# A change to a kernel

A Trainium2 kernel in raw Bass. Each change is traced through the code before it is run; then its result is given, and at the end why.

## The inputs

From the reference program:

~~~python
D_MODEL = 1024
BATCH = 1
SEQ = 256
DEPTH = 1
DEC_BATCH = 1
DEC_SEQ = 64
PAST_LEN = 512
CHUNK = 64
EPS = 1e-6
D_S5 = 512
S5_GROUP = 16
S5_GROUPS = D_S5 // S5_GROUP
S5_STATE = 64
ML_HEADS = 4
ML_HEAD_DIM = 128
D_ML = ML_HEADS * ML_HEAD_DIM
N_EXPERTS = 32
TOP_K = 4
D_FF = 1024
SWIGLU_LIMIT = 7.0
SWIGLU_ALPHA = 1.702
MOE_BLOCK = 128
D_IN = D_S5 + 4 * D_ML + 2 * ML_HEADS + 2 * D_MODEL
kernel_name = 'hybrid_s5_mlstm_moe_stream_step'
~~~

The reference program's inputs, by name, type and shape:

~~~text
x_prompt: float32 [1, 256, 1024]
x_sample: float32 [1, 64, 1024]
state_s5_re: float32 [1, 1, 32, 64]
state_s5_im: float32 [1, 1, 32, 64]
state_ml_C: float32 [1, 1, 4, 128, 128]
state_ml_n: float32 [1, 1, 4, 128]
state_ml_m: float32 [1, 1, 4]
norm_mix: float32 [1, 1024]
w_in: float32 [1, 1024, 4616]
b_ig: float32 [1, 4]
b_fg: float32 [1, 4]
s5_a_re: float32 [1, 32, 64]
s5_a_im: float32 [1, 32, 64]
s5_log_dt: float32 [1, 32]
s5_b_re: float32 [1, 32, 64, 16]
s5_b_im: float32 [1, 32, 64, 16]
s5_c_re: float32 [1, 32, 16, 64]
s5_c_im: float32 [1, 32, 16, 64]
s5_d: float32 [1, 512]
w_s5_glu: float32 [1, 512, 2048]
ml_gn: float32 [1, 512]
w_ml_out: float32 [1, 512, 1024]
w_out: float32 [1, 1024, 1024]
norm_moe: float32 [1, 1024]
w_router: float32 [1, 1024, 32]
b_router: float32 [1, 32]
w_gate_up: float32 [1, 32, 1024, 2048]
b_gate_up: float32 [1, 32, 2048]
w_down: float32 [1, 32, 1024, 1024]
b_down: float32 [1, 32, 1024]
norm_final: float32 [1024]
~~~

## The kernel

This version passes the check below. Parts that the changes do not touch are left out, as marked.

~~~python
from contextlib import ExitStack
import numpy as np
import concourse.bass as bass
from concourse import mybir
P = 128
ALU = mybir.AluOpType
ACT = mybir.ActivationFunctionType
AX_X = mybir.AxisListType.X
F32 = mybir.dt.float32
BF16 = mybir.dt.bfloat16
I32 = mybir.dt.int32
U32 = mybir.dt.uint32
D = 1024
DK = D // P
TP, TS = 256, 64
T = TP + TS
TILES = [(0, 128), (128, 128), (256, 64)]
# ... lines 18 to 23 left out
NE, TOPK, FF = 32, 4, 1024
FK = FF // P
SLOT = 64
MAXB = -(-T // SLOT)
# ... lines 28 to 38 left out
C_ID, C_TRI, C_ONE, C_SLOT, C_EXP = 0, 128, 256, 384, 512
# ... lines 40 to 68 left out
        at = C_PAIR + (h % 2) * P + CH * (h // 2)
# ... lines 70 to 74 left out
def hybrid_stream_step(nc, a, out):
    with ExitStack() as ctx:
# ... lines 77 to 79 left out
        def S(name):
            if name not in sems:
                sems[name] = ctx.enter_context(nc.semaphore(name))
            return sems[name]
        class Order:
            def __init__(self, eng, name):
                self.eng, self.sem, self.count = eng, S(name), 0
            def start(self, ins):
                self.count += 1
                ins.then_inc(self.sem, 1)
            def wait(self):
                self.eng.wait_ge(self.sem, self.count)
            def __call__(self, ins):
                self.start(ins)
                self.wait()
        FIRST = CHUNKS * WIDE
        big = sb("big", [P, FIRST + 3 * DK * T + 4 * T])
        ring, after = big[:, 0:FIRST], big[:, FIRST:]
        m2 = sb("m2", [P, 12288])
        acc = sb("acc", [P, 3, D])
# ... lines 100 to 103 left out
        st = sb("st", [P, 24])
# ... lines 105 to 107 left out
        cum = sb("cum", [1, NE + 1], I32)
        cumf = sb("cumf", [1, 4, NE + 1])
        psum = ctx.enter_context(nc.psum_tensor("psum", [P, 8, 512], F32))
        PJ = [psum[:, 0], psum[:, 1], psum[:, 4], psum[:, 5]]
        GB, UB, DB, HB, XB, PTB, CB = 0, 1, 2, 3, 4, 5, 6
        XT = (2, 6, 4)
        LAST = (CB, GB, DB)
        ident = cst[:, C_ID:C_ID + P]
        ones = cst[:, C_ONE:C_ONE + P]
        def flat(t):
            n = len(t.shape)
            if n == 2:
                return t[:, :]
            names = " ".join("abcde"[:n - 1])
            return t.rearrange(f"p {names} -> p ({names})")
        def cut(ap, *dims):
            names = "abcde"[:len(dims)]
            return ap.rearrange(f"p ({' '.join(names)}) -> p {' '.join(names)}", **dict(zip(names, dims)))
# ... lines 126 to 193 left out
        osb = w.take(512)
# ... lines 195 to 197 left out
        pt = w.take(T)
# ... lines 199 to 205 left out
        square2 = cut(m2[:, 0:3 * D], 3, D)
        bd3 = cut(w.take(D // 2).bitcast(BF16), 1, D)[0:3 * NE, 0]
        nfb = nmb
# ... lines 209 to 307 left out
        def _(sp):
            for i, (t0, n) in enumerate(TILES):
                sp.dma_start(acc[0:n, i, :], x_rows[i]).then_inc(S(f"x_landed{i}"), 16)
# ... lines 311 to 314 left out
            for g, dmas in enumerate(groups):
# ... lines 316 to 344 left out
                if g == 23:
# ... lines 346 to 348 left out
                    for i, (t0, n) in enumerate(TILES):
                        sp.dma_start(acc[0:n, i, :], x_rows[i]).then_inc(S("res_landed"), 16)
# ... lines 351 to 364 left out
            sp.dma_start(nfb, a["norm_final"].rearrange("(a d) -> a d", a=1).to_broadcast([P, D])).then_inc(S("nfb_landed"), 16)
# ... lines 366 to 387 left out
            for i, (t0, n) in enumerate(TILES):
                sp.wait_ge(S("y_ready"), i + 1)
                sp.dma_start(y_rows[i], acc[0:n, i, :]).then_inc(S("y_stored"), 16)
            sp.wait_ge(S("y_stored"), 48)
        @block.tensor
        def _(pe):
# ... lines 394 to 421 left out
            def group_used(j, n=1):
                pe.wait_ge(S("pj_done"), j + 1)
                pe.sem_inc(S("group_used"), n)
# ... lines 425 to 429 left out
            def gate_part(_):
                pe.wait_ge(S("wg_landed"), 32)
                for r in range(2):
                    for q in range(4):
                        mm = pe.matmul(psum[32 * q:32 * q + 32, 5, 0:T], wg[:, 4 * r + q, :], xnT[:, 4 * r + q, :],
                                       start=(r == 0), stop=(r == 1), skip_group_check=True)
# ... lines 436 to 446 left out
            def c_matrix(_):
                pe.wait_ge(S("cpad_ready"), 1)
                pe.wait_ge(S("setup_read"), SETUP_B)
                for k in range(2):
                    for q in range(4):
                        mm = turn(psum[:, 6 + k, q * P:(q + 1) * P], flat(cpad[:, k, q]), P)
                mm.then_inc(S("setup_turned"), 1)
            def b_matrix(_):
                pe.wait_ge(S("bpad_ready"), 1)
                for k in range(2):
                    for q in range(4):
                        mm = turn(psum[:, 6 + k, q * P:(q + 1) * P], flat(bpad[:, k, 4 * q:4 * q + 4]), P)
                mm.then_inc(S("setup_turned"), 1)
            def row_columns(_):
                pe.wait_ge(S("rows_ready"), 1)
                for n, k in enumerate((R_WI, R_WE, R_M)):
                    for c in range(NC):
                        for hp in range(2):
                            o = (n * NC + c) * 2
                            pe.matmul(psum[half(hp), 5, o:o + 2], by_chunk(k)[:, c, :], ident[0:H, 2 * hp:2 * hp + 2],
                                      start=True, stop=True, skip_group_check=True)
                for h in range(H):
                    mm = pe.matmul(psum[:, 5, DEC_AT + h * NC:DEC_AT + (h + 1) * NC], head(h, P), by_chunk(R_WI)[:, :, CH - 1],
                                   start=True, stop=True, skip_group_check=True)
                mm.then_inc(S("cols_mm"), 1)
            def decay_matrix(a_):
# ... lines 473 to 475 left out
                pe.matmul(psum[:, 6 + a_, 0:T], cst2[0:H, c:c + P], rows[R_AL], start=True, stop=False, skip_group_check=True)
                for c in range(NC):
                    for hp in range(2):
                        mm = pe.matmul(psum[half(hp), 6 + a_, c * CH:(c + 1) * CH], by_chunk(R_A)[:, c, :], head(2 * hp + a_, CH),
                                       start=False, stop=(c == NC - 1), skip_group_check=True)
                mm.then_inc(S("dm_done"), 1)
            def s5_in(j):
# ... lines 483 to 488 left out
                for k, u in enumerate((uT, uT2)):
                    s = slice(32 * ((j + 2 * k) % 4), 32 * ((j + 2 * k) % 4) + 32)
                    mm = pe.matmul(psum[:, 2 + k, 0:T], btz[s, k, t, :], u[s, t, :], start=True, stop=True)
                mm.then_inc(S("bu_done"), 1)
            def s5_out(t):
# ... lines 494 to 497 left out
                for k in range(2):
                    for q in range(4):
                        mm = pe.matmul(psum[32 * q:32 * q + 32, 4, 0:T], ctt[:, k, t, 32 * q:32 * q + 32],
                                       hh[:, (4 * t + q) % HH, k, :], start=(k == 0), stop=(k == 1), skip_group_check=True)
                mm.then_inc(S("y_done"), 1)
            def natural(n):
# ... lines 504 to 508 left out
                for i, c in enumerate(range(2 * n, min(2 * n + 2, NC))):
                    for a_ in range(2):
                        for hp in range(2):
                            mm = pe.matmul(psum[half(hp), 6 + n % 2, (2 * i + a_) * HD:(2 * i + a_ + 1) * HD],
                                           kT[:, 2 * hp + a_, c * CH:(c + 1) * CH], ident, start=True, stop=True, skip_group_check=True)
                mm.then_inc(S("nat_done"), 1)
            def scores(a_):
                if a_ == 0:
                    pe.wait_ge(S("nat_read"), 3)
                for c in range(NC):
                    for hp in range(2):
                        mm = pe.matmul(psum[half(hp), 6 + a_, c * CH:(c + 1) * CH], kT[:, 2 * hp + a_, c * CH:(c + 1) * CH],
                                       qT[:, 2 * hp + a_, c * CH:(c + 1) * CH], start=True, stop=True, skip_group_check=True)
                mm.then_inc(S("sc_done"), 1)
            def cols(a_):
                return slice(a_ * (HD + 1), (a_ + 1) * (HD + 1))
            def chunk(c):
                if c > 0:
# ... lines 527 to 530 left out
                    for a_ in range(2):
                        for hp in range(2):
                            h = 2 * hp + a_
                            mm = pe.matmul(psum[half(hp), 4, cols(a_)], qT[:, h, c * CH:(c + 1) * CH], state[:, h, :],
                                           start=True, stop=True, skip_group_check=True)
# ... lines 536 to 541 left out
                for a_ in range(2):
                    for hp in range(2):
                        mm = pe.matmul(psum[:, 6 + hp, cols(a_)], kn[half(hp), c, a_, :], vw[half(hp), a_, :],
                                       start=True, stop=True, skip_group_check=True)
# ... lines 546 to 551 left out
                for a_ in range(2):
                    for hp in range(2):
                        mm = pe.matmul(psum[half(hp), 2 + hp, cols(a_)], wt[half(hp), a_, c, :], vn[half(hp), c, a_, :],
                                       start=True, stop=True, skip_group_check=True)
# ... lines 556 to 581 left out
            for i, (t0, n) in enumerate(TILES):
# ... lines 583 to 626 left out
            for g in range(G_OUT, G_OUT + 4):
                pe.wait_ge(S(f"slot_landed{g % 3}"), landed[g])
                for i, (t0, n) in enumerate(TILES):
                    pe.wait_ge(S(f"pj_free{j % 2}"), last_read(j))
                    for k in range(DK):
                        mm = pe.matmul(bank(j)[0:n, 0:256], gS[:, k, t0:t0 + n], cut(wr[:, g % 3], DK, 256)[:, k, :],
# ... lines 633 to 636 left out
            def rows_turned(i):
                t0, n = TILES[i]
# ... lines 639 to 642 left out
            def logits(i):
                t0, n = TILES[i]
                pe.wait_ge(S("xmT_ready"), i + 1)
                for k in range(DK):
                    for at in range(0, P, n):
                        mm = pe.matmul(psum[at:at + n, i, 0:NE], xnT[:, k, t0:t0 + n], wrt[:, 2 * (k % 4) + k // 4, :],
                                       start=(k == 0), stop=(k == DK - 1), skip_group_check=True)
# ... lines 650 to 657 left out
            for i, (t0, n) in enumerate(TILES):
                pe.wait_ge(S("mask_ready"), i + 1)
                for b in range(i + 1):
                    nb = TILES[b][1]
                    before = cst[0:nb, C_TRI:C_TRI + n] if b == i else ones[0:nb, 0:n]
                    for at in range(0, P, n):
                        pe.matmul(psum[at:at + n, 4, i * NE:(i + 1) * NE], before, msk[0:nb, b, :],
                                  start=(b == 0), stop=(b == i), skip_group_check=True)
            for b in range(3):
                nb = TILES[b][1]
                mm = pe.matmul(psum[0:1, 3, 0:NE], ones[0:nb, 0:1], msk[0:nb, b, :], start=(b == 0), stop=(b == 2))
            mm.then_inc(S("ranks"), 1)
            def gather(g):
                pe.wait_ge(S("p_ready"), g + 1)
                for k in range(DK):
                    for n, (q, i) in enumerate(PARTS):
                        mm = pe.matmul(psum[:, XB, k * SLOT:(k + 1) * SLOT], parts[:, q, i, k * P:(k + 1) * P], pb[:, i, :],
                                       start=(n == 0), stop=(n == len(PARTS) - 1))
                mm.then_inc(S("gathered"), 1)
            def combine(g, i):
                t0, n = TILES[i]
# ... lines 679 to 681 left out
                pe.wait_ge(S("added"), 6 * g + (2 * i + 2))
                pe.sem_inc(S("combine_go"), 1)
                for hf in range(2):
                    s64 = slice(SLOT * hf, SLOT * hf + SLOT)
                    mm = pe.matmul(psum[0:n, CB + hf, :], pt[s64, t0:t0 + n], osb[s64, :], start=True, stop=True)
                mm.then_inc(S("combined"), 1)
# ... lines 688 to 694 left out
            def expert(turn_, r):
                e = turn_ * TURN + r
                first = pe.value_load(cum[0:1, bass.ds(e, 1)], min_val=0, max_val=NE * MAXB)
                end = pe.value_load(cum[0:1, bass.ds(e + 1, 1)], min_val=1, max_val=NE * MAXB)
                with pe.Fori(first, end) as g:
                    pe.wait_ge(S("gu_read"), 2 * g + 2)
                    pe.wait_ge(S("xe_ready"), g + 1)
                    for c in range(GU_CHUNKS):
                        pe.wait_ge(S(f"w_landed{slot(r, c)}"), 16 * loads(turn_, r, c))
                        for k in range(2):
                            for gu in range(2):
                                for hf in range(2):
                                    base = slot(r, c) * WIDE + k * CHUNK + gu * FF + hf * 512
                                    mm = pe.matmul(psum[SLOT * hf:SLOT * hf + SLOT, GB + gu, :], xeT[:, GU_CHUNKS * k + c, :], big[:, base:base + 512],
                                                   start=(c + k == 0), stop=(c == GU_CHUNKS - 1 and k == 1), skip_group_check=True)
                                if c == GU_CHUNKS - 1 and k == 1 and gu == 0:
                                    mm.then_inc(S("gate_done"), 1)
                            if c == GU_CHUNKS - 1 and k == 0:
                                pe.wait_ge(S("csel_ready"), g + 1)
                                for gu in range(2):
                                    for hf in range(2):
                                        base = gu * FF + hf * 512
                                        pe.matmul(psum[SLOT * hf:SLOT * hf + SLOT, GB + gu, :], csel, bgu3[0:3 * NE, base:base + 512],
                                                  start=False, stop=False, skip_group_check=True)
# ... lines 719 to 722 left out
                    for i, (t0, n) in enumerate(TILES):
                        mm = turn(psum[:, PTB, t0:t0 + n], pw[0:n, i, :], n)
# ... lines 725 to 732 left out
                    for hf in range(2):
                        mm = pe.matmul(psum[SLOT * hf:SLOT * hf + SLOT, DB, :], csel, bd3[:, hf * 512:(hf + 1) * 512],
                                       start=True, stop=False, skip_group_check=True)
                    mm.then_inc(S("csel_used"), 1)
                    for c in range(DN_CHUNKS):
                        k_down = slot(r, GU_CHUNKS + c)
                        pe.wait_ge(S(f"w_landed{k_down}"), 16 * loads(turn_, r, GU_CHUNKS + c))
                        for m in range(4):
                            if c == 0 and m == 0:
                                pe.wait_ge(S("lo_ready"), g + 2)
                            if c == 0 and m == 2:
                                pe.wait_ge(S("hi_copied"), g + 2)
                            for hf in range(2):
                                base = k_down * WIDE + m * D + hf * 512
                                mm = pe.matmul(psum[SLOT * hf:SLOT * hf + SLOT, DB, :], hT[:, m, c, :], big[:, base:base + 512],
                                               start=False, stop=(c == DN_CHUNKS - 1 and m == 3), skip_group_check=True)
                        mm.then_inc(S("chunks_used"), 1)
            with pe.Fori(0, NE // TURN) as turn_:
# ... lines 751 to 765 stand in the diff
            def deviation(i, n, k):
                act.wait_ge(S("ss"), 3 * k + i + 1)
                nc.scalar.activation(st[0:n, 6 + i:7 + i], st[0:n, i:i + 1], ACT.Sqrt, bias=st[0:n, 13:14], scale=1.0 / D).then_inc(S("rms"), 1)
            nc.scalar.preload_act_table(ACT.Sqrt)
            for i, (t0, n) in enumerate(TILES):
                act.wait_ge(S(f"x_landed{i}"), 16)
                nc.scalar.activation(xn[0:n, i, :], acc[0:n, i, :], ACT.Square, accum_out=st[0:n, i:i + 1]).then_inc(S("ss"), 1)
                if i == 0:
                    act.wait_ge(S("eps_set"), 1)
                deviation(i, n, 0)
            act.wait_ge(S("prm_landed"), 80)
            nc.scalar.activation(prm[:, LDT, 2:4], prm[:, LDT, 0:2], ACT.Exp).then_inc(S("factors"), 1)
# ... lines 778 to 785 left out
            def publish(j, name):
                act.wait_ge(S("pj_free0"), j // 2 + 1)
                act.wait_ge(S("pj_free1"), (j + 1) // 2)
                act.sem_inc(S(name), 1)
# ... lines 790 to 792 left out
            def gate_sum(_):
# ... lines 794 to 797 left out
                act.sem_inc(S("gate_rows"), 1)
# ... lines 799 to 802 left out
            def sines(q):
                js = slice(4 * q, 4 * q + 4)
# ... lines 805 to 807 left out
                sine(sn[:, js, TP:T], sn[:, js, 0:TS], ACT.Sin, scale=2 * PI_IN).then_inc(S("sines"), 1)
                act.wait_ge(S("sines"), 5 * q + 2)
                sine(ct[:, js, TP:T], ct[:, js, 0:TS], ACT.Sin, bias=quarter, scale=-2 * PI_IN).then_inc(S("sines"), 1)
# ... lines 811 to 813 left out
            def state_in(_):
                act.wait_ge(S("setup_turned"), SETUP_STATE)
                do(nc.scalar.copy(cn0[:, :, 0:HD], cut(psum[:, 6, :], H, HD)))
                nc.scalar.copy(cn0[:, :, HD], psum[:, 7, 0:H]).then_inc(S("setup_read"), 1)
            def c_matrix(_):
                act.wait_ge(S("setup_turned"), SETUP_C)
                do(nc.scalar.copy(flat(ctt[:, 0]), psum[:, 6, :]))
                nc.scalar.mul(flat(ctt[:, 1]), psum[:, 7, :], -1.0).then_inc(S("setup_read"), 1)
            def b_matrix(_):
                act.wait_ge(S("setup_turned"), SETUP_B)
                do(nc.scalar.copy(flat(btz[:, 0]), psum[:, 6, :]))
                do(nc.scalar.copy(flat(btz[64:128, 1]), psum[0:64, 7, :]))
                do(nc.scalar.copy(flat(btz[0:64, 1]), psum[64:128, 7, :]))
                act.sem_inc(S("setup_read"), 1)
# ... lines 828 to 831 left out
            def row_columns(_):
                act.wait_ge(S("cols_mm"), 1)
                do(nc.scalar.copy(wcol[:, 0:2], cut(psum[:, 5, 0:2 * NC * 2], 2, NC, 2)))
                do(nc.scalar.activation(wcol[:, 2], cut(psum[:, 5, 2 * NC * 2:3 * NC * 2], NC, 2), ACT.Exp, scale=-1.0))
                nc.scalar.copy(flat(dec), psum[:, 5, DEC_AT:DEC_AT + H * NC]).then_inc(S("cols_ready"), 1)
# ... lines 837 to 839 left out
            def natural(n):
                act.wait_ge(S("nat_done"), n + 1)
                c1 = min(2 * n + 2, NC)
                nc.scalar.copy(kn[:, 2 * n:c1], cut(psum[:, 6 + n % 2, 0:(c1 - 2 * n) * 2 * HD], c1 - 2 * n, 2, HD)).then_inc(S("nat_read"), 1)
# ... lines 844 to 846 left out
            def states_out(s):
                act.wait_ge(S("co_done"), s + 1)
                nc.scalar.copy(flat(stage[s][0]), psum[:, 6, :]).then_inc(S("co_read"), 1)
# ... lines 850 to 856 left out
            def s5_last(j):
                act.wait_ge(S("h_ready"), j + 1)
                last = hh[:, j % HH, :, TP - 1:T:TS]
                nc.scalar.copy(fin[:, :, j].rearrange("p (w r) -> p r w", w=2), last).then_inc(S("fin_ready"), 1)
            def s5_out_states(_):
                act.wait_ge(S("finT"), 1)
                do(nc.scalar.copy(stage5, cut(psum[0:NJ, 2, :], 4, P)))
                for n, o in enumerate((2, 3, 7, 8)):
# ... lines 865 to 869 left out
            for j in range(T_GLU):
# ... lines 871 to 879 left out
                elif j < 16:
                    c0, n = ((0, 2), (2, 1), (3, 1), (4, 1))[j - 12]
                    act.wait_ge(S("pj_done"), j + 1)
                    nc.scalar.copy(vn[:, c0:c0 + n, :, 0:HD], cut(bank(j)[:, 0:n * 2 * HD], n, 2, HD)).then_inc(S(f"pj_free{j % 2}"), 1)
# ... lines 884 to 929 left out
            for q in range(3):
                r32 = slice(q * NE, (q + 1) * NE)
                nc.scalar.copy(sel[r32], ident[r32, r32][:, :, None].to_broadcast([NE, NE, SLOT])).then_inc(S("sel_ready"), 1)
# ... lines 933 to 937 left out
            def root_table():
                do(nc.scalar.activation(st[0:1, 12:13], ones[0:1, 0:1], ACT.Sqrt))
            root_table()
            def root(i):
                n = TILES[i][1]
                act.wait_ge(S("x1_ready"), i + 1)
                nc.scalar.activation(rest[0:n, i, :], acc[0:n, i, :], ACT.Square, accum_out=st[0:n, i:i + 1]).then_inc(S("ss"), 1)
                deviation(i, n, 1)
            root(0)
            for i, (t0, n) in enumerate(TILES):
# ... lines 948 to 954 left out
            middle(2, TS)
            for i, (t0, n) in enumerate(TILES):
                act.wait_ge(S("top_ready"), i + 1)
                _, t8, _, f8 = top[i]
                nc.scalar.activation(f8[:, 4:8], t8[:, 0:4], ACT.Exp, bias=f8[:, 8:9], accum_out=f8[:, 9:10]).then_inc(S("top_exp"), 1)
            act.wait_ge(S("cum_ready"), 1)
            nc.scalar.preload_act_table(ACT.Sigmoid)
            with act.Fori(0, NE) as e:
                first = act.value_load(cum[0:1, bass.ds(e, 1)], min_val=0, max_val=NE * MAXB)
                end = act.value_load(cum[0:1, bass.ds(e + 1, 1)], min_val=1, max_val=NE * MAXB)
                with act.Fori(first, end) as g:
                    act.wait_ge(S("gu_read"), 2 * g + 3)
                    nc.scalar.activation(sg, gm, ACT.Sigmoid, scale=ALPHA).then_inc(S("sg_ready"), 1)
                    act.wait_ge(S("turned"), 2 * g + 1)
                    nc.scalar.activation(flat(hT[:, 0:2]), psum[:, HB, 0:2 * P], ACT.Copy).then_inc(S("lo_ready"), 1)
                    act.wait_ge(S("chunks_used"), CHUNKS * g + 2 * CHUNKS)
                    act.wait_ge(S("combined"), 3 * g + 3)
# ... lines 972 to 979 stand in the diff
        def _(pool):
# ... lines 981 to 986 stand in the diff
                for par in range(2):
                    c = C_PAR - C_KEEP + par
                    do(nc.gpsimd.tensor_scalar(cpad[:, k, :, par, :], cnat[:, k], cst2[:, c:c + 1], None, ALU.mult))
            pool.sem_inc(S("cpad_ready"), 1)
            pool.wait_ge(S("xnT_ready"), 3)
            nc.gpsimd.memset(vn[:, :, :, HD:HD + 1], 1.0).then_inc(S("vn_ones"), 1)
            def s5_in(j):
                b, o = j % 2, j % HH
                C, Sn = ct[:, j, :], sn[:, j, :]
                if j % 4 == 0:
                    pool.wait_ge(S("sines"), 5 * (j // 4 + 1))
                pool.wait_ge(S("g_ready"), j + 1)
# ... lines 999 to 1007 left out
                tt(hh[:, o, 1, :], hh[:, o, 1, :], ptmp[:, 1, :], ALU.add).then_inc(S("h_ready"), 1)
# ... lines 1009 to 1029 left out
            pool.sem_inc(S("zeros_set"), 1)
            for name, n in (("cur_set", 1), ("added", 2), ("gu_read", 2), ("lo_ready", 1), ("hi_copied", 1), ("gathered", 1),
                            ("pt_done", 1), ("pool_pw", 3), ("csel_used", 1), ("chunks_used", CHUNKS)):
                pool.sem_inc(S(name), n)
            pool.wait_ge(S("ss"), 6)
            pool.wait_ge(S("group_used"), 28)
            do(nc.gpsimd.memset(pt, 0.0))
            pool.sem_inc(S("osb_ready"), 1)
            pool.sem_inc(S("pt_ready"), 1)
            pool.wait_ge(S("cum_ready"), 1)
            with pool.Fori(0, NE) as e:
                first = pool.value_load(cum[0:1, bass.ds(e, 1)], min_val=0, max_val=NE * MAXB)
                end = pool.value_load(cum[0:1, bass.ds(e + 1, 1)], min_val=1, max_val=NE * MAXB)
                pool.wait_ge(S("cur_set"), first + e + 1)
                pool.sem_inc(S("pool_go"), 1)
                nc.gpsimd.tensor_copy(cur[:, 0:3], tab[:, bass.ds(e, 1), 0:3].rearrange("p a b -> p (a b)")).then_inc(S("cur_set"), 1)
                with pool.Fori(first, end) as g:
# ... lines 1047 to 1049 left out
                    pool.sem_inc(S("pool_go"), 1)
                    for i in range(3):
                        ts(pb[:, i, :], cst[:, C_SLOT:C_SLOT + SLOT], cur[:, i:i + 1], None, ALU.is_equal).then_inc(S("pool_p"), 1)
                    pool.wait_ge(S("pool_p"), 3 * g + 3)
                    pool.sem_inc(S("p_ready"), 1)
                    pool.wait_ge(S("sel_ready"), 3)
                    pool.wait_ge(S("csel_used"), g + 1)
                    pool.sem_inc(S("pool_go"), 1)
# ... lines 1058 to 1060 left out
                    pool.sem_inc(S("pool_go"), 1)
# ... lines 1062 to 1064 left out
                    pool.sem_inc(S("pool_go"), 1)
# ... lines 1066 to 1069 left out
                    pool.sem_inc(S("pw_ready"), 1)
                    ts(cur[:, 0:3], cur[:, 0:3], float(SLOT), None, ALU.subtract).then_inc(S("cur_set"), 1)
            pool.sem_inc(S("p_ready"), 1)
        @block.vector
        def _(dve):
            v = nc.vector
            do = Order(dve, "dve_order")
            def inverse_rms(i, n, k):
                dve.wait_ge(S("rms"), 3 * k + i + 1)
                do(v.reciprocal(st[0:n, 9 + i:10 + i], st[0:n, 6 + i:7 + i]))
                return st[0:n, 9 + i:10 + i]
            def scaled(i):
                n = TILES[i][1]
                inv = inverse_rms(i, n, 0)
                v.tensor_scalar(xn[0:n, i, :], acc[0:n, i, :], inv, None, ALU.mult).then_inc(S("xn_ready"), 1)
            v.memset(st[:, 13:14], EPS).then_inc(S("eps_set"), 1)
# ... lines 1086 to 1090 left out
            for i, (t0, n) in enumerate(TILES):
# ... lines 1092 to 1094 left out
                src = cut(flat(psum[:, 2 + 2 * i:4 + 2 * i, :]), DK, P)[:, :, 0:n]
                v.tensor_tensor(xnT[:, :, t0:t0 + n], src, vc[:, 0:DK][:, :, None].to_broadcast([P, DK, n]),
# ... lines 1097 to 1101 left out
            v.tensor_tensor(cut(q(X0), 2, S5P), cut(q(A_RE), 2, S5P), dt, ALU.mult).then_inc(S("angles"), 1)
            do(v.tensor_tensor(cut(q(DAI), 2, S5P), cut(q(A_IM), 2, S5P), dt, ALU.mult))
            do(v.tensor_scalar(q(X1), q(DAI), 1.0 / TWO_PI, ROUND, ALU.mult, ALU.add))
            do(v.tensor_scalar(q(X1), q(X1), ROUND, None, ALU.subtract))
            do(v.scalar_tensor_tensor(out=q(RED), in0=q(X1), scalar=-PI2_A, in1=q(DAI), op0=ALU.mult, op1=ALU.add))
            do(v.scalar_tensor_tensor(out=q(RED), in0=q(X1), scalar=-PI2_B, in1=q(RED), op0=ALU.mult, op1=ALU.add))
            do(v.scalar_tensor_tensor(out=q(RED), in0=q(X1), scalar=-PI2_C, in1=q(RED), op0=ALU.mult, op1=ALU.add))
# ... lines 1109 to 1111 left out
            do(v.tensor_scalar(q(X2), q(X2), TWO_PI / 4, None, ALU.add))
            dve.sem_inc(S("angles"), 1)
# ... lines 1114 to 1118 left out
            do(v.tensor_tensor(q(DEN), q(DEN), q(X2), ALU.add))
# ... lines 1120 to 1123 left out
            do(v.tensor_tensor(q(FR), q(FR), q(X2), ALU.add))
# ... lines 1125 to 1129 left out
            dve.sem_inc(S("prm_ready"), 1)
            def s5_columns(_):
                dve.wait_ge(S("prmT"), 1)
                v.tensor_copy(flat(pcol), psum[:, 2, 0:6 * NJ]).then_inc(S("pcol_ready"), 1)
                dve.wait_ge(S("pcol_ready"), 1)
                dve.wait_ge(S("bnat_landed"), 32)
                dve.wait_ge(S("bpad_zero"), 1)
                fr = pcol[:, M_FR, :][:, :, None].to_broadcast([P, NJ, S5C])
                fi = pcol[:, M_FI, :][:, :, None].to_broadcast([P, NJ, S5C])
                for n, (f, k) in enumerate(((fr, 0), (fi, 1), (fr, 1), (fi, 0))):
                    do(v.tensor_tensor(btmp2[:, n], bnat[:, k], f, ALU.mult))
                for par in range(2):
                    s, c = slice(64 * par, 64 * par + 64), slice(S5C * par, S5C * par + S5C)
                    do(v.tensor_tensor(bpad[s, 0, :, c], btmp2[s, 0], btmp2[s, 1], ALU.subtract))
                    do(v.tensor_tensor(bpad[s, 1, :, c], btmp2[s, 2], btmp2[s, 3], ALU.add))
                dve.sem_inc(S("bpad_ready"), 1)
            def doubled(x, k, m):
# ... lines 1147 to 1149 left out
                do(v.tensor_tensor(span(m), span(0), by, ALU.add))
                do(v.tensor_scalar(k, span(m), ROUND, ROUND, ALU.add, ALU.subtract))
                do(v.tensor_tensor(span(m), span(m), k, ALU.subtract))
            def turns(part):
                js = (slice(0, 4), slice(4, NJ))[part]
# ... lines 1155 to 1161 left out
                dve.sem_inc(S("turns"), 1)
# ... lines 1163 to 1166 left out
            def gate_scan(_):
# ... lines 1168 to 1171 left out
                do(v.tensor_tensor_scan(R[R_B], seg, R[R_LF], 0.0, ALU.mult, ALU.add))
                do(v.tensor_tensor_scan(R[R_M][:, 0:TP], R[R_LF][:, 0:TP], R[R_IG][:, 0:TP], 0.0, ALU.add, ALU.max))
                do(v.tensor_tensor_scan(R[R_M][:, TP:T], R[R_LF][:, TP:T], R[R_IG][:, TP:T], bcol[0:H, 1:2], ALU.add, ALU.max))
# ... lines 1175 to 1178 left out
                do(v.tensor_tensor(wi[:, 1:NCP, :], al[:, 1:NCP, :], m[:, 0:NCP - 1, CH - 1:CH].to_broadcast([H, NCP - 1, CH]), ALU.add))
                do(v.tensor_scalar(wi[:, NCP, :], al[:, NCP, :], bcol[0:H, 1:2], None, ALU.add))
                do(v.tensor_tensor(by_chunk(R_WE), by_chunk(R_A), al[:, :, CH - 1:CH].to_broadcast([H, NC, CH]), ALU.add))
                dve.sem_inc(S("wexp"), 1)
            def decay_matrix(a_):
                dve.wait_ge(S("dm_done"), a_ + 1)
                mask = cst2[:, C_CAUSAL - C_KEEP:C_CAUSAL - C_KEEP + CH][:, None, :].to_broadcast([P, NC, CH])
                v.tensor_tensor(wt[:, a_], cut(psum[:, 6 + a_, 0:T], NC, CH), mask, ALU.add).then_inc(S("dm_read"), 1)
            def s5_in(j):
# ... lines 1188 to 1198 left out
                do.wait()
                do.start(v.tensor_tensor(zz[:, b, 0, :], zz[:, b, 0, :], dtmp[:, 0, :], ALU.add))
                dve.wait_ge(S("bu_read"), j + 1)
                do(v.tensor_tensor(zz[:, b, 1, :], zz[:, b, 1, :], dtmp[:, 1, :], ALU.subtract))
                for k in range(2):
                    mag = pcol[:, M_MAG, j:j + 1]
                    zp, zs = zz[:, b, k, 0:TP], zz[:, b, k, TP:T]
                    do.start(v.tensor_tensor_scan(zp, mag.to_broadcast([P, TP]), zp, 0.0, ALU.mult, ALU.add))
                    do.start(v.tensor_tensor_scan(zs, mag.to_broadcast([P, TS]), zs, pcol[:, M_H0R + k, j:j + 1], ALU.mult, ALU.add))
                do.wait()
                dve.sem_inc(S("g_ready"), 1)
            def s5_out(t):
                dve.wait_ge(S("y_done"), t + 1)
                do(v.scalar_tensor_tensor(out=uT[:, t, :], in0=uT[:, t, :], scalar=vc[:, 8 + t:9 + t], in1=psum[:, 4, 0:T],
                                          op0=ALU.mult, op1=ALU.add))
                dve.sem_inc(S("y_read"), 1)
            def weigh(a_):
                dve.wait_ge(S("sc_done"), a_ + 1)
                dve.wait_ge(S("wt_ready"), a_ + 1)
                v.tensor_tensor(flat(wt[:, a_]), psum[:, 6 + a_, 0:T], flat(wt[:, a_]), ALU.mult).then_inc(S("st_ready"), 1)
# ... lines 1219 to 1222 left out
            def chunk(c):
# ... lines 1224 to 1227 left out
                else:
                    old = cn[:, c % 2] if c < NCP else cn0
                    for h in range(H):
                        do.start(v.scalar_tensor_tensor(out=new[:, h, :], in0=old[:, h, :], scalar=dec[:, h, c:c + 1],
                                                        in1=psum[:, 6 + h // 2, (h % 2) * 129:(h % 2) * 129 + 129],
                                                        op0=ALU.mult, op1=ALU.add))
                    do.wait()
                dve.sem_inc(S("cn_ready"), 1)
# ... lines 1236 to 1239 left out
                else:
                    dve.wait_ge(S("b_done"), c)
                    wi = wcol[:, 0, c, :][:, :, None].to_broadcast([P, 2, HD + 1])
                    do(v.tensor_tensor(num, cut(psum[:, 4, 0:2 * (HD + 1)], 2, HD + 1), wi, ALU.mult))
                for hp in range(2):
                    r64 = slice(CH * hp, CH * hp + CH)
                    inner = cut(psum[r64, 2 + hp, 0:2 * (HD + 1)], 2, HD + 1)
                    if c == 0:
                        do.start(v.tensor_copy(num[r64], inner))
                    else:
                        do.start(v.tensor_tensor(num[r64], num[r64], inner, ALU.add))
                do.wait()
                dve.sem_inc(S("num_read"), 1)
# ... lines 1253 to 1261 left out
                do.wait()
                for a_ in range(2):
                    do.start(v.bn_aggr(mv[:, a_, :], bns[:, a_, :]))
                do.wait()
                v.tensor_scalar(d2, mv[:, :, 1], EPS, None, ALU.add).then_inc(S("var_ready"), 1)
# ... lines 1267 to 1271 left out
                do.wait()
                dve.sem_inc(S("hn_ready"), 1)
            def turn(c):
# ... lines 1275 to 1280 left out
                do.wait()
                dve.sem_inc(S("hT_read"), 1)
# ... lines 1283 to 1301 left out
            for i in range(DK):
# ... lines 1303 to 1311 left out
                v.tensor_tensor(gS[:, i, :], gS[:, i, :], gtmp[i % 2], ALU.add).then_inc(S("mix_ready"), 1)
# ... lines 1313 to 1315 left out
            def turned_rows(i):
                t0, n = TILES[i]
                dve.wait_ge(S("xmT"), i + 1)
                src = cut(flat(psum[:, XT[i]:XT[i] + 2, :]), DK, P)[:, :, 0:n]
                v.tensor_copy(xnT[:, :, t0:t0 + n], src).then_inc(S("xmT_ready"), 1)
            def residual(gg, i):
                n = TILES[i][1]
                j = T_OUT + 3 * gg + i
                dve.wait_ge(S("pj_done"), j + 1)
                x = acc[0:n, i, 256 * gg:256 * gg + 256]
                v.tensor_tensor(x, x, bank(j)[0:n, 0:256], ALU.add).then_inc(S(f"pj_free{j % 2}"), 1)
                dve.wait_ge(S(f"pj_free{j % 2}"), j // 2 + 1)
            def first_rest(i):
                n = TILES[i][1]
# ... lines 1330 to 1332 left out
            def last_rest(i):
                n = TILES[i][1]
# ... lines 1335 to 1339 left out
            for i, (t0, n) in enumerate(TILES):
                residual(3, i)
                dve.sem_inc(S("x1_ready"), 1)
# ... lines 1343 to 1345 left out
                inv = inverse_rms(i, n, 1)
                if i == 2:
                    dve.wait_ge(S("group_used"), 28)
                v.scalar_tensor_tensor(out=cut(xm[i][0:n, :], 2, D // 2), in0=halves(acc[0:n, i, :]), scalar=inv, in1=halves(nmb[0:n, :]),
# ... lines 1350 to 1358 left out
            for group in ((0,), (1, 2)):
                if group == (1, 2):
                    first_rest(2)
                for i in group:
                    n, lg, t8, i8, f8 = of(i)
                    dve.wait_ge(S("logits"), i + 1)
                    do.start(v.tensor_tensor(lg, psum[0:n, i, 0:NE], brt[0:n, :], ALU.add))
                do.wait()
# ... lines 1367 to 1369 left out
                do.wait()
# ... lines 1371 to 1373 left out
                do.wait()
# ... lines 1375 to 1377 left out
                do.wait()
                for k in range(TOPK):
                    for i in group:
# ... lines 1381 to 1384 left out
                        else:
                            do.start(v.scalar_tensor_tensor(out=m, in0=exps[0:n, :], scalar=f8[:, k:k + 1], in1=m,
                                                            op0=ALU.is_equal, op1=ALU.add))
                    do.wait()
                dve.sem_inc(S("mask_ready"), len(group))
# ... lines 1390 to 1394 left out
            for i in range(3):
                do.start(v.scalar_tensor_tensor(out=tab[:, :, i], in0=psum[:, 4, i * NE:(i + 1) * NE], scalar=1.0, in1=msk[:, i, :],
                                                op0=ALU.add, op1=ALU.mult))
            cnt = psum[0:1, 3, 0:NE]
            do(v.tensor_scalar(cumf[:, 0, 1:], cnt, float(SLOT), 1.0, ALU.is_gt, ALU.add))
            for b in range(2, MAXB):
                do(v.scalar_tensor_tensor(out=cumf[:, (b - 1) % 2, 1:], in0=cnt, scalar=float(b * SLOT), in1=cumf[:, b % 2, 1:],
                                          op0=ALU.is_gt, op1=ALU.add))
            do(v.tensor_tensor_scan(cumf[:, 2, 1:], ones[0:1, 0:NE], cumf[:, (MAXB - 2) % 2, 1:], 0.0, ALU.mult, ALU.add))
            do(v.tensor_copy(cum[:, :], cumf[:, 2, :]))
            dve.sem_inc(S("cum_ready"), 1)
            last_rest(1)
            last_rest(2)
            for i, (t0, n) in enumerate(TILES):
# ... lines 1409 to 1412 left out
                for k in range(TOPK):
                    dst = tk[0:n, :] if k else lg
                    do(v.tensor_scalar(dst, exps[0:n, :], f8[:, k:k + 1], f8[:, 11 + k:12 + k], ALU.is_equal, ALU.mult))
                    if k:
                        do(v.tensor_tensor(lg if k < TOPK - 1 else tab[0:n, :, 3 + i], lg, tk[0:n, :], ALU.add))
            dve.sem_inc(S("gates_tab"), 1)
            def x_columns(g):
                dve.wait_ge(S("gathered"), g + 2)
                v.tensor_copy(flat(xeT), psum[:, XB, :]).then_inc(S("xe_ready"), 1)
            def add(g, i):
                n = TILES[i][1]
                dve.wait_ge(S("combined"), 3 * g + (i + 1))
                for hf in range(2):
                    x = acc[0:n, i, hf * 512:(hf + 1) * 512]
                    v.tensor_tensor(x, x, psum[0:n, CB + hf, :], ALU.add).then_inc(S("added"), 1)
            x_columns(0)
            with dve.Fori(0, NE) as e:
                first = dve.value_load(cum[0:1, bass.ds(e, 1)], min_val=0, max_val=NE * MAXB)
                end = dve.value_load(cum[0:1, bass.ds(e + 1, 1)], min_val=1, max_val=NE * MAXB)
                with dve.Fori(first, end) as g:
                    for i in range(3):
                        add(g, i)
                    dve.wait_ge(S("gate_done"), g + 1)
                    v.tensor_scalar(gm, psum[:, GB, :], LIMIT, None, ALU.min).then_inc(S("gu_read"), 1)
                    dve.wait_ge(S("chunks_used"), CHUNKS * g + (CHUNKS + GU_CHUNKS))
                    v.tensor_scalar(um, psum[:, UB, :], LIMIT, -LIMIT, ALU.min, ALU.max).then_inc(S("gu_read"), 1)
                    dve.wait_ge(S("sg_ready"), g + 1)
                    v.tensor_tensor(sg, gm, sg, ALU.mult).then_inc(S("swished"), 1)
                    dve.wait_ge(S("swished"), g + 1)
                    dve.wait_ge(S("gu_read"), 2 * g + 4)
                    v.scalar_tensor_tensor(out=flat(hm), in0=um, scalar=1.0, in1=sg, op0=ALU.add, op1=ALU.mult).then_inc(S("hm_ready"), 1)
                    dve.wait_ge(S("pt_done"), g + 2)
                    v.tensor_copy(pt, psum[:, PTB, 0:T]).then_inc(S("pt_ready"), 1)
# ... lines 1446 to 1466 stand in the diff
        "s5_c_re", "s5_c_im", "s5_d", "w_s5_glu", "ml_gn", "w_ml_out", "w_out", "norm_moe", "w_router",
        "b_router", "w_gate_up", "b_gate_up", "w_down", "b_down", "norm_final"]
_STATES = [(1, 1, S5G, S5P), (1, 1, S5G, S5P), (1, 1, H, HD, HD), (1, 1, H, HD), (1, 1, H)]
_OUTS = [(1, TP, D), (1, TS, D)] + _STATES + _STATES
def kernel(**inputs):
    import numpy as _np
    import concourse.bacc as _bacc
    from concourse import mybir as _mybir
    from concourse.bass_utils import run_bass_kernel_spmd as _run
    nc = _bacc.Bacc("TRN2", target_bir_lowering=False, num_devices=1)
    arrays, args = {}, {}
    for name in _INS + ["consts"]:
        x = shape_constants() if name == "consts" else _np.ascontiguousarray(inputs[name])
        arrays[f"in_{name}_dram"] = x
        args[name] = nc.dram_tensor(f"in_{name}_dram", x.shape, _mybir.dt.from_np(x.dtype), kind="ExternalInput").ap()
    outs = [nc.dram_tensor(f"out_{i}_dram", s, F32, kind="ExternalOutput").ap() for i, s in enumerate(_OUTS)]
# ... lines 1483 to 1485 left out
~~~

## The check

Each version is built for the chip and then run in the instruction-level simulator with its race detector on. The run must end, and the outputs must be finite and agree with the reference within bounds. A version can fail by a data race, a semaphore race, a deadlock, NaN or inf, wrong values, a read of memory that it has not written, or a refusal by the build. The simulator fills memory that was never written with NaN and refuses most reads of bytes that still belong to an earlier tile.

## Change 1, to the kernel above

~~~diff
--- before.py
+++ after.py
@@ -751,15 +751,28 @@
                 for r in range(TURN):
                     expert(turn_, r)
             blocks = pe.value_load(cum[0:1, NE:NE + 1], min_val=1, max_val=NE * MAXB)
+            pe.wait_ge(S("added"), 6 * blocks + 2)
+            pe.sem_inc(S("combine_go"), 1)
+            def stream(i):
+                t0, n = TILES[i]
+                for hf in range(2):
+                    pe.matmul(psum[0:n, LAST[i] + hf, :], ident[:, 0:n], acc[:, i, hf * 512:(hf + 1) * 512],
+                              start=True, stop=False, skip_group_check=True)
+            def weighted(i):
+                t0, n = TILES[i]
+                for hf in range(2):
+                    s64 = slice(SLOT * hf, SLOT * hf + SLOT)
+                    mm = pe.matmul(psum[0:n, LAST[i] + hf, :], pt[s64, t0:t0 + n], osb[s64, :], start=(i == 1), stop=True,
+                                   skip_group_check=True)
+                mm.then_inc(S("sums"), 1)
+            stream(0)
             pe.wait_ge(S("osb_ready"), blocks + 1)
             pe.wait_ge(S("pt_ready"), blocks + 1)
-            pe.wait_ge(S("added"), 6 * blocks + 2)
             pe.sem_inc(S("combine_go"), 1)
-            for i, (t0, n) in enumerate(TILES):
-                for hf in range(2):
-                    s64 = slice(SLOT * hf, SLOT * hf + SLOT)
-                    mm = pe.matmul(psum[0:n, LAST[i] + hf, :], pt[s64, t0:t0 + n], osb[s64, :], start=True, stop=True)
-                mm.then_inc(S("combined"), 1)
+            weighted(0)
+            weighted(1)
+            stream(2)
+            weighted(2)
         @block.scalar
         def _(act):
             do = Order(act, "act_order")
@@ -972,8 +985,13 @@
                     nc.scalar.activation(osb, psum[:, DB, :], ACT.Copy).then_inc(S("osb_ready"), 1)
             root_table()
             for i, (t0, n) in enumerate(TILES):
-                act.wait_ge(S("acc_ready"), i + 1)
-                nc.scalar.activation(square2[0:n, i, :], acc[0:n, i, :], ACT.Square, accum_out=st[0:n, i:i + 1]).then_inc(S("ss"), 1)
+                if i == 1:
+                    act.wait_ge(S("acc_ready"), 1)
+                    x = cut(acc[0:n, i, :], 2, 512)
+                else:
+                    act.wait_ge(S("sums"), i + 1)
+                    x = psum[0:n, LAST[i]:LAST[i] + 2, :]
+                nc.scalar.activation(cut(square2[0:n, i, :], 2, 512), x, ACT.Square, accum_out=st[0:n, i:i + 1]).then_inc(S("ss"), 1)
                 deviation(i, n, 2)
             act.wait_ge(S("states_stored"), 160)
         @block.gpsimd
@@ -981,6 +999,8 @@
             do = Order(pool, "pool_order")
             nc.gpsimd.memset(wg, 0.0).then_inc(S("wg_zero"), 1)
             nc.gpsimd.memset(bpad, 0.0).then_inc(S("bpad_zero"), 1)
+            pool.wait_ge(S("bpad_zero"), 1)
+            do(nc.gpsimd.memset(acc[TS:P, 2, :], 0.0))
             pool.wait_ge(S("cnat_landed"), 32)
             pool.wait_ge(S("cst2_landed"), 16)
             for k in range(2):
@@ -1446,21 +1466,19 @@
                     x_columns(g + 1)
                     dve.wait_ge(S("turned"), 2 * g + 2)
                     v.tensor_copy(flat(hT[:, 2:4]), psum[:, UB, 0:2 * P]).then_inc(S("hi_copied"), 1)
-            blocks = dve.value_load(cum[0:1, NE:NE + 1], min_val=1, max_val=NE * MAXB)
             dve.wait_ge(S("nfb_landed"), 16)
-            def last_adds(i):
-                n = TILES[i][1]
-                dve.wait_ge(S("combined"), 3 * blocks + (i + 1))
-                for hf in range(2):
-                    x = acc[0:n, i, hf * 512:(hf + 1) * 512]
-                    v.tensor_tensor(x, x, psum[0:n, LAST[i] + hf, :], ALU.add).then_inc(S("added"), 1)
-                dve.wait_ge(S("added"), 6 * blocks + (2 * i + 4))
-                dve.sem_inc(S("acc_ready"), 1)
-            for i in range(3):
-                last_adds(i)
+            dve.wait_ge(S("sums"), 2)
+            for hf in range(2):
+                x = acc[:, 1, hf * 512:(hf + 1) * 512]
+                do.start(v.tensor_tensor(x, x, psum[:, LAST[1] + hf, :], ALU.add))
+            do.wait()
+            dve.sem_inc(S("acc_ready"), 1)
             for i, (t0, n) in enumerate(TILES):
                 inv = inverse_rms(i, n, 2)
-                v.scalar_tensor_tensor(out=acc[0:n, i, :], in0=acc[0:n, i, :], scalar=inv, in1=nfb[0:n, :],
+                if i != 1:
+                    dve.wait_ge(S("sums"), i + 1)
+                x = acc[0:n, i, :] if i == 1 else flat(psum[0:n, LAST[i]:LAST[i] + 2, :])
+                v.scalar_tensor_tensor(out=acc[0:n, i, :], in0=x, scalar=inv, in1=nfb[0:n, :],
                                        op0=ALU.mult, op1=ALU.mult).then_inc(S("y_ready"), 1)
 _INS = ["x_prompt", "x_sample", "state_s5_re", "state_s5_im", "state_ml_C", "state_ml_n", "state_ml_m",
         "norm_mix", "w_in", "b_ig", "b_fg", "s5_a_re", "s5_a_im", "s5_log_dt", "s5_b_re", "s5_b_im",
~~~

### Trace

1. The diff, hunk by hunk.
- PE tail: the `added` wait moves first. `stream(i)` puts `ident @ acc[:, i]` into banks `LAST[i]`, `LAST[i]+1`. `weighted(i)` adds `pt`/`osb` products and increments the new semaphore `sums`, replacing `combined`. The order is stream 0, weighted 0, weighted 1, stream 2, weighted 2.
- ACT tail: tiles 0 and 2 square from PSUM after `sums`; tile 1 squares from `acc` after `acc_ready` 1. Output and input become 3-D `[n, 2, 512]`.
- Pool start: a wait on `bpad_zero`, then `acc[64:128, 2, :]` is set to 0.
- DVE tail: `blocks` and `last_adds` go. Only tile 1 is added into `acc`. The final scaling takes tiles 0 and 2 from PSUM.

2. PE, bank map. `LAST = (CB, GB, DB)` is (6, 0, 2), so tile 0 uses banks 6 and 7, tile 1 uses 0 and 1, tile 2 uses 2 and 3. Is bank 6/7 free when `stream(0)` starts, earlier than any tail matmul before? Its last users are `combine(g, i)` and DVE's `add(g, i)`. `added` starts with 2 from Pool and gains 2 for each of three tiles per block. With blocks = 1 the total after the loop is 8 = 6*1+2; with blocks = 40 it is 242 = 6*40+2. `pe.wait_ge(S("added"), 6 * blocks + 2)` therefore needs every add of the last trip. It waits for both the PSUM reads and the `acc` writes, so `stream(0)` reads a settled `acc`. The same count closes the question of stale `acc` for tile 2.

3. Could that wait block for ever? The adds of the last trip stand at the head of DVE's body and depend on `combined` 3*(blocks-1)+3 from PE's loop, which has been issued before the tail. No later PE tail instruction feeds it.

4. Banks 0 to 3 in the tail. `weighted(1)` and `stream(2)` follow `pe.wait_ge(S("osb_ready"), blocks + 1)`. Pool gives 1, ACT one per block, so the count means that ACT has read DB of the last block. That read follows the down matmuls, which waited `lo_ready` g+2 (bank 3 read) and `hi_copied` g+2 (bank 1 read). The GB read is ordered through `gu_read`, `sg_ready` and the activation chain that produces `hm`. Every old reader is done.

5. Accumulation flags. Tile 0: `stream` has `start=True, stop=False` on bank 6 and then bank 7; `weighted(0)` has `start=(i == 1)`, hence False, and adds to each. Tile 1: no stream, and start is True. Tile 2: stream start True on banks 2 and 3, then False. Each group has its own bank, so the first matmul's clearing of a bank's written bits, which the Trainium skill's PSUM page describes, hits no other open group. The M = 64 output covers whole quadrants, 0 and 1.

6. Two row tiles into one bank? `weighted` uses K = 64 at partitions 0 for hf 0 and 64 for hf 1, which go to different banks. `stream` uses all 128 rows in the same bank before a 64-row tile. The two share rows, and the Trainium skill's TensorE page says that matmuls start and complete in program order; the PSUM page's measured collision is between different row tiles of one tiling mode. Nothing printed makes that case here.

7. Operands of `stream`: lhsT `ident[:, 0:n]` is [128, n], rhs [128, 512] in fp32, output [n, 512], one bank. Legal. For tile 2, K is 128 while only rows 0..63 of `acc` hold data. `ident[64:128, 0:64]` is zero, but zero times NaN would be NaN. Who writes those rows? The new `do(nc.gpsimd.memset(acc[TS:P, 2, :], 0.0))`. All other printed writes of tile 2 use `0:n` with n = 64, so nothing printed overwrites it. If something did leave finite values, the zero block of `ident` would still remove them.

8. Is that memset ordered with others? The x DMA writes rows 0..63 of tile 2, disjoint. Pool waits for it through `pool_order`, then later releases `cpad_ready`, which PE waits on before its tail. The extra `do` shifts only Pool's own counter, kept in `self.count`, so later waits follow. One open point: x is loaded into `acc` a second time at `g == 23`, which hints that `acc` may serve as scratch in between. Those definitions are left out, so whether another engine writes these rows without an order after Pool cannot be settled here. Printed lines show no such writer.

9. ACT. Tile 0 waits `sums` 1, which comes from the last matmul of `weighted(0)`; earlier matmuls have completed by then. `psum[0:n, 6:8, :]` is 1024 fp32 elements over two adjacent banks, inside the ScalarE page's 4K PSUM limit. `cut(square2[0:n, i, :], 2, 512)` has the same shape. The accumulator adds along the free dimension; each instruction still has one [n, 1] output, so the sum covers the 1024 elements. The square2 write times match the old ones: tile 0 after the first tile's matmuls, tile 1 after the second's, tile 2 after the third's. No new overlap with PE's reads of `pt` or `osb` arises.

10. Bank conflicts among engines. While ACT reads 6/7, PE may write 0/1 or 2/3 and DVE may read 0/1 after `sums` 2; these are different banks. DVE's reading of 0/1 begins after `weighted(1)`, and PE does not return to them. DVE reads 6/7 only after `inverse_rms(0, ...)` waits `rms` 7, which follows ACT's square of tile 0. Banks 2/3 follow `rms` 9 likewise, plus `sums` 3.

11. DVE. `do.start` twice and `do.wait()` order both halves of tile 1 before `acc_ready`. ACT waits `acc_ready` 1, which has one increment now. DVE overwrites `acc` tile 1 only after `rms` 8. Writes of `acc` tiles 0 and 2 come after `sums` 1 and 3, hence after PE's stream reads. The final `scalar_tensor_tensor` has one PSUM tensor, with `nfb` in SBUF, so the limit of one PSUM tensor input is kept.

12. Removed counts. `combined` and `added` lose their tail increments. Apart from PE's tail wait `6 * blocks + 2`, the printed waits on them are per-block: ACT's `3 * g + 3`, DVE's `3 * g + (i + 1)`, PE's `6 * g + ...`. The only tail waits on `combined` were in `last_adds`, which is gone. `ss` still receives three increments for `deviation(i, n, 2)`, and `y_ready` three. Circularity: ACT tile 0 needs PE only; tile 1 needs DVE's add, which needs `sums` 2; DVE's scaling of tile 0 needs `rms` 7. No cycle.

13. Values. Tile 0 and 2 now sum x and the last block's contribution in PSUM fp32 by an identity product, and tile 1 adds as before. Each final row is residual plus all blocks, scaled by the inverse rms and `nfb`. The old sum is the same.

14. Weighing. No fault is established. The riskiest new access is PE's read of all 128 rows of `acc[:, 2]`, closed by the memset of rows 64..127 and the zero block of `ident`. What remains is the unseen use of `acc` between its two loads and a 3-D accumulating ACT read. The forecast is a pass.

Verdict before the run: it passes the check (chance of passing: 77 in 100).

### Result

The version passed the check.

## Why change 1 passed

A near version failed with a data race:

~~~text
RaceCondition: Serialization hazard (Pool instruction with Q7 core 4 writing SBUF partitions 64-79 then Pool instruction with Q7 core 0 writing SBUF partitions 64-79): the earlier instruction is Pool instruction #6 and engine Pool is only synchronized with Pool instructions through #4 when the current instruction issues; two Q7 cores both reading, or both writing, the same 16 SBUF partitions at the same time can corrupt data and hang the Pool engine (seen on trn2 hardware). Make the Pool engine wait for the earlier instruction's completion before it issues the current one.
Earlier instruction:
[cut]
~~~

From that version to this one:

~~~diff
--- before.py
+++ after.py
@@ -1000,4 +1000,5 @@
             nc.gpsimd.memset(wg, 0.0).then_inc(S("wg_zero"), 1)
             nc.gpsimd.memset(bpad, 0.0).then_inc(S("bpad_zero"), 1)
+            pool.wait_ge(S("bpad_zero"), 1)
             do(nc.gpsimd.memset(acc[TS:P, 2, :], 0.0))
             pool.wait_ge(S("cnat_landed"), 32)
~~~

The place most easily broken is the new Pool memset of `acc[TS:P, 2, :]`. It starts at partition 64, while the memset of `bpad` just before it starts at partition 0. In a Pool compute instruction the Q7 cores are counted from the operand's start partition, so partitions 64-79 are written by core 4 in the earlier instruction and by core 0 in the later one. The GPSIMD page says consecutive Pool instructions are no barrier between cores; the message adds the rule that two cores writing the same 16 partitions at once can corrupt data and hang the engine.

`pool.wait_ge(S("bpad_zero"), 1)` keeps it right: `bpad_zero` is incremented by the `bpad` memset itself, so Pool issues the next memset only after that one has completed. The near version lacks only this line, and its message names core 4 then core 0 on partitions 64-79; core 0 on partitions 64-79 means a start at partition 64, which fits the `acc` memset. The message does not name instruction #6 by buffer, but the wait on the `bpad` memset's completion is what removes the fault. The bytes differ, so the hazard concerns cores and partitions, not an overlap of data. On the other side, `do(...)` waits for the new memset before the `cpad` work.

The rest of the change holds mainly through `added`, `osb_ready`, `pt_ready`, `sums`, `acc_ready` and `rms`.

The trace in hindsight. Steps 2, 4, 5, 9, 10 and 11 carried the PSUM and semaphore order. The real Pool risk was missed: step 8 asks about bytes ("disjoint"), Pool's counter and the order towards other engines, and never tests the `bpad_zero` wait that step 1 lists.

Step 7 holds: the zero block of `ident` removes finite values but not NaN, so of the two closures that step 14 names, the memset is the one that matters.

Steps 4 (the chain to `hm`) and 8 (use of `acc` between its loads) rested on left-out lines; the pass settles step 8's doubt for the simulator. Step 6's row-tile doubt is settled by the run only for the checker; the chip is not run.

To carry over. When a Pool instruction with a different start partition is added after another Pool instruction, and both read or both write some of the same 16 SBUF partitions, check that a wait or an explicit drain makes Pool wait for the earlier one's completion, even if the two touch different buffers.
